# A change to a kernel

A Trainium2 kernel in Tile. Each change is traced through the code before it is run; then its result is given, and at the end why.

## The inputs

From the reference program:

~~~python
D_MODEL = 1024
BATCH = 1
SEQ = 256
DEPTH = 2
HEAD_DIM = 64
CONV_CH = 256
CONV_WIDTH = 31
DSA_HEADS = 6
MOBA_HEADS = 6
DSA_W = DSA_HEADS * HEAD_DIM
MOBA_W = MOBA_HEADS * HEAD_DIM
MIX_W = CONV_CH + DSA_W + MOBA_W
IDX_HEADS = 4
IDX_DIM = 32
DSA_TOPK = 256
DSA_Q_BLOCK = 128
MOBA_BLOCK = 256
MOBA_TOPK = 3
MOBA_Q_BLOCK = 16
ROPE_THETA = 500000.0
ROPE_FRACTION = 4
N_EXPERTS = 16
N_EXPERT_GROUPS = 4
EXPERTS_PER_GROUP = N_EXPERTS // N_EXPERT_GROUPS
TOP_K = 2
D_EXPERT = 256
EPS = 1e-6
IN_SPLITS = (CONV_CH, CONV_CH, DSA_W, HEAD_DIM, HEAD_DIM, IDX_HEADS * IDX_DIM, IDX_DIM, IDX_HEADS, MOBA_W, MOBA_W, MOBA_W)
IN_W = 2 * CONV_CH + DSA_W + 2 * HEAD_DIM + IDX_HEADS * IDX_DIM + IDX_DIM + IDX_HEADS + 3 * MOBA_W
kernel_name = 'hybrid_conv_dsa_moba_moe_block'
F32 = jnp.float32
_drawn_inputs = setup_inputs
def setup_inputs(seed: int = 0) -> dict:
    key = jax.random.key(seed)
    ks = jax.random.split(key, 18)
    def nrm(k, shape, s):
        return jax.random.normal(k, shape, F32) * s
    return {
        'x': nrm(ks[0], (BATCH, SEQ, D_MODEL), 1.0),
        'c': nrm(ks[1], (BATCH, D_MODEL), 1.0),
        'w_ada': nrm(ks[2], (DEPTH, D_MODEL, 6 * D_MODEL), 0.5 * D_MODEL ** -0.5),
        'b_ada': nrm(ks[3], (DEPTH, 6 * D_MODEL), 0.02),
        'g_mix': 1.0 + nrm(ks[4], (DEPTH, D_MODEL), 0.02),
        'w_in': nrm(ks[5], (DEPTH, D_MODEL, IN_W), D_MODEL ** -0.5),
        'w_dw': nrm(ks[6], (DEPTH, CONV_WIDTH, CONV_CH), CONV_WIDTH ** -0.5),
        'b_dw': nrm(ks[7], (DEPTH, CONV_CH), 0.02),
        'ln_conv_g': 1.0 + nrm(ks[8], (DEPTH, CONV_CH), 0.02),
        'ln_conv_b': nrm(ks[9], (DEPTH, CONV_CH), 0.02),
        'w_o': nrm(ks[10], (DEPTH, MIX_W, D_MODEL), MIX_W ** -0.5),
        'g_ffn': 1.0 + nrm(ks[11], (DEPTH, D_MODEL), 0.02),
        'w_router': nrm(ks[12], (D_MODEL, N_EXPERTS), D_MODEL ** -0.5),
        'b_router': nrm(ks[13], (N_EXPERTS,), 0.01),
        'w_gate': nrm(ks[14], (DEPTH, N_EXPERTS, D_MODEL, D_EXPERT), D_MODEL ** -0.5),
        'w_up': nrm(ks[15], (DEPTH, N_EXPERTS, D_MODEL, D_EXPERT), D_MODEL ** -0.5),
        'w_down': nrm(ks[16], (DEPTH, N_EXPERTS, D_EXPERT, D_MODEL), D_EXPERT ** -0.5),
        'g_final': 1.0 + nrm(ks[17], (D_MODEL,), 0.02),
    }
def setup_inputs(seed=0):
    import zlib
    import numpy as np
    out = dict(_drawn_inputs(seed))
    spreads = {}
    factors = {'b_dw': 2.899, 'ln_conv_g': 2.867, 'ln_conv_b': 4.159, 'g_final': 2.876}
    for name, (base, spread) in spreads.items():
        noise = np.random.default_rng([zlib.crc32(name.encode()), seed]).standard_normal(out[name].shape)
        drawn = base * np.exp(spread * noise) if base else spread * noise
        out[name] = __import__('jax').numpy.asarray(drawn.astype(out[name].dtype))
    for name, factor in factors.items():
        out[name] = (out[name] * factor).astype(out[name].dtype)
    return out
~~~

## The kernel

This version passes the check below. Parts that the changes do not touch are left out, as marked.

~~~python
import math
from contextlib import ExitStack
import concourse.bass as bass
import concourse.tile as tile
from concourse import mybir
from concourse._compat import with_exitstack
from concourse.masks import make_identity
F32 = mybir.dt.float32
F32R = mybir.dt.float32r
BF16 = mybir.dt.bfloat16
I32 = mybir.dt.int32
AF = mybir.ActivationFunctionType
OP = mybir.AluOpType
AX = mybir.AxisListType
ET = mybir.EngineType
PSUM = bass.MemoryType.PSUM
P = 128
DM = 1024
KT = DM // P
SEQ = 256
NT = SEQ // P
DEPTH = 2
HD = 64
CONV_CH = 256
CW = 31
NE = 16
FE = 256
CAP = 64
TAKE = (3, 4)
EPS = 1e-6
NEG = -1.0e30
GONE = -3.0e38
RBIG = 1024.0
TOPK = 64
QSCALE = HD ** -0.5
LSCALE = 32 ** -0.5
RING = 14
UNITS = ("sh1", "sc1", "g1", "sh2", "sc2", "g2")
BLK = 32
IXW = 292
IN_PARTS = {"cu": 0, "cg": 256, "d0": 512, "d1": 768, "q0": 1188, "q1": 1444, "m0": 1700, "m1": 1956}
@with_exitstack
def block_kernel(ctx: ExitStack, tc: tile.TileContext, x, c, w_ada, b_ada, g_mix, w_in, w_dw, b_dw, ln_conv_g,
                 ln_conv_b, w_o, g_ffn, w_router, b_router, w_gate, w_up, w_down, g_final, rope, out):
    nc = tc.nc
    V, S, G, T = nc.vector, nc.scalar, nc.gpsimd, nc.tensor
    cp = ctx.enter_context(tc.tile_pool(name="cp", bufs=1))
    ring = ctx.enter_context(tc.tile_pool(name="ring", bufs=RING))
    sm = ctx.enter_context(tc.tile_pool(name="sm", bufs=2))
    ps = ctx.enter_context(tc.tile_pool(name="ps", bufs=8, space=PSUM))
    cnt = [0]
    def bank(shape, dt=F32):
        cnt[0] += 1
        return ps.tile(shape, dt, tag="bank", name=f"bank{cnt[0]}", bufs=8)
    loads, wt, issued, freed = [], {}, [0], [0]
    def pump():
        while issued[0] < len(loads) and issued[0] - freed[0] < RING:
            key, shape, parts = loads[issued[0]]
            t = ring.tile(shape, F32, tag="w", name=f"w{issued[0]}")
            for dst, src in parts(t):
                nc.sync.dma_start(out=dst, in_=src)
            wt[key] = t
            issued[0] += 1
    def done(*keys):
        for key in keys:
            del wt[key]
            freed[0] += 1
        pump()
    def add_ada(l, *names):
        for nm in names:
            for kq in range(4):
                c0 = UNITS.index(nm) * DM
                src = w_ada[l, kq * 256:(kq + 1) * 256, c0:c0 + DM].rearrange("(k p) n -> p k n", p=P)
                loads.append((("ada", l, nm, kq), [P, 2, DM], lambda t, src=src: [(t, src)]))
    def add_win(l, *names):
        for name in names:
            if name == "ix":
                for kh in range(2):
                    rows = w_in[l, kh * 512:(kh + 1) * 512, :].rearrange("(k p) n -> p k n", p=P)
                    loads.append((("win", l, "ix", kh), [P, 4, IXW],
                                  lambda t, r=rows: [(t[:, :, 0:164], r[:, :, 1024:1188]),
                                                     (t[:, :, 164:IXW], r[:, :, 2212:2340])]))
            else:
                src = w_in[l, :, IN_PARTS[name]:IN_PARTS[name] + 256].rearrange("(k p) n -> p k n", p=P)
                loads.append((("win", l, name), [P, KT, 256], lambda t, src=src: [(t, src)]))
    def add_wo(l):
        for kp in (1, 2, 3, 0):
            src = w_o[l, kp * 256:(kp + 1) * 256, :].rearrange("(k p) n -> p k n", p=P)
            loads.append((("wo", l, kp), [P, 2, DM], lambda t, src=src: [(t, src)]))
    def moe_src(l, pr, nm, h, n=2):
        r = slice(h * (DM // n), (h + 1) * (DM // n))
        if nm == "d":
            src = w_down[l, 2 * pr:2 * pr + 2, :, r].rearrange("e (k p) n -> p e k n", p=P)
        else:
            w = w_gate if nm == "g" else w_up
            src = w[l, 2 * pr:2 * pr + 2, r, :].rearrange("e (k p) f -> p e k f", p=P)
        return [src[:, e] for e in range(2)]
    def add_moe(l):
        for pr in range(NE // 2):
            for h in range(4):
                srcs = [moe_src(l, pr, nm, h, 4) for nm in "gu"]
                loads.append((("gu", l, pr, h), [P, 2, 2, 2, FE],
                              lambda t, srcs=srcs: [(t[:, e, :, w], srcs[w][e]) for e in range(2) for w in range(2)]))
            for h in range(2):
                srcs = moe_src(l, pr, "d", h)
                loads.append((("d", l, pr, h), [P, 2, 2, 512],
                              lambda t, srcs=srcs: [(t[:, e], srcs[e]) for e in range(2)]))
    add_ada(0, "sc1", "sh1")
    for l in range(DEPTH):
        add_win(l, "ix", "cu", "cg", "d0", "d1", "q0", "q1")
# ... lines 111 to 118 left out
        if l + 1 < DEPTH:
            add_ada(l + 1, "sh1")
    ident = cp.tile([P, P], F32, name="ident")
    make_identity(nc, ident)
    causal = cp.tile([P, 3 * P], F32, name="causal")
    tri = cp.tile([P, P], BF16, name="tri")
    ones_b = cp.tile([P, P], BF16, name="ones_b")
    V.memset(ones_b, 1.0)
    mean_d = cp.tile([P, P], F32, name="mean_d")
    V.memset(mean_d, 1.0 / DM)
    mean_c = cp.tile([P, P], F32, name="mean_c")
    V.memset(mean_c, 1.0 / CONV_CH)
    iota_s = cp.tile([P, CAP], F32, name="iota_s")
    desc4 = cp.tile([P, 4], F32, name="desc4")
    low4 = cp.tile([P, 4, 4], F32, name="low4")
# ... lines 134 to 136 left out
    sel2 = cp.tile([P, 2], F32, name="sel2")
# ... lines 138 to 140 left out
    sel17 = cp.tile([P, NE + 1], F32, name="sel17")
    msel = cp.tile([P, 32], F32, name="msel")
    V.memset(msel, 0.0)
    V.memset(msel[:, NE:NE + 1], 1.0 / DM)
    eps_t = cp.tile([P, 1], F32, name="eps_t")
    V.memset(eps_t, EPS)
    xT = cp.tile([P, KT, SEQ], F32, name="xT")
    par = cp.tile([P, 60], F32, name="par")
    NR1 = DEPTH * CW * 2
    wdw = cp.tile([P, NR1], F32, name="wdw")
    bada = cp.tile([P, 96], F32, name="bada")
    ropet = cp.tile([P, NT, 48], F32, name="ropet")
    wr = cp.tile([P, KT, 32], F32, name="wr")
    brt = cp.tile([P, NE], F32, name="brt")
    cB = cp.tile([P, KT, 32], F32, name="cB")
    mod = {}
    with tc.tile_pool(name="ini", bufs=1) as ini:
        rows2 = ini.tile([60, P], F32, name="rows2")
# ... lines 159 to 166 left out
        xin = ini.tile([P, NT, DM], F32, name="xin")
        nc.scalar.dma_start(out=xin, in_=x.rearrange("b (t p) d -> p (b t) d", p=P))
        rows3 = ini.tile([96, P], F32, name="rows3")
        nc.scalar.dma_start(out=rows3, in_=b_ada.rearrange("l (k p) -> (l k) p", p=P))
        rows1 = ini.tile([NR1, P], F32, name="rows1")
# ... lines 172 to 178 left out
        for lo in (0, 2 * P):
            G.affine_select(out=causal[:, lo:lo + P], in_=causal[:, lo:lo + P], compare_op=OP.is_ge, fill=NEG,
                            base=0, pattern=[[-1, P]], channel_multiplier=1)
        trif = ini.tile([P, P], F32, name="trif")
        G.memset(trif, 1.0)
        G.affine_select(out=trif, in_=trif, compare_op=OP.is_gt, fill=0.0, base=0, pattern=[[1, P]],
                        channel_multiplier=-1)
        V.tensor_copy(tri, trif)
        G.iota(iota_s, pattern=[[1, CAP]], base=-int(RBIG), channel_multiplier=0,
               allow_small_or_imprecise_dtypes=True)
        G.iota(desc4, pattern=[[-1, 4]], base=4, channel_multiplier=0, allow_small_or_imprecise_dtypes=True)
        V.tensor_add(sel17, ident[:, 0:17], ident[:, 32:49])
        V.tensor_add(sel17, sel17, ident[:, 64:81])
        V.tensor_add(sel17, sel17, ident[:, 96:113])
        V.tensor_scalar(brt, brt, 0.5, None, OP.add)
        pst = bank([P, 384])
        T.transpose(pst[:, 0:60], rows2, ident[:60, :60])
        V.tensor_copy(par, pst[:, 0:60])
        cT = par[:, 44:52]
        cth = sm.tile([P, KT], F32, name="cth")
        S.activation(cth, cT, AF.Tanh, scale=0.5)
        ca = sm.tile([P, KT], F32, name="ca")
        V.scalar_tensor_tensor(out=ca, in0=cth, scalar=1.0, in1=cT, op0=OP.add, op1=OP.mult)
        V.tensor_scalar(cB, ca[:, :, None].to_broadcast([P, KT, 32]), 0.5, None, OP.mult)
        for kp in range(KT // 2):
            pt = bank([P, 2, SEQ])
            for i in range(2):
                for t in range(NT):
                    T.transpose(pt[:, i, t * P:(t + 1) * P], xin[:, t, (2 * kp + i) * P:(2 * kp + i + 1) * P], ident)
            V.tensor_copy(xT[:, 2 * kp:2 * kp + 2, :], pt)
        pst = bank([P, 384])
        T.transpose(pst[:, 128:128 + 96], rows3, ident[:96, :96])
        T.transpose(pst[:, 256:256 + NR1], rows1, ident[:NR1, :NR1])
        V.tensor_copy(bada, pst[:, 128:128 + 96])
        V.tensor_copy(wdw, pst[:, 256:256 + NR1])
    def warm(func, src):
        t = sm.tile([P, 1], F32, name="warm", tag="warm", bufs=2)
        S.activation(t, src[:, 0:1], func, bias=eps_t, scale=0.0)
    class Ada:
        def __init__(self, l, nm):
            self.l, self.nm, self.pa, self.kq = l, nm, None, 0
        def part(self):
# ... lines 221 to 223 left out
            W = wt["ada", self.l, self.nm, kq]
# ... lines 225 to 231 left out
            if self.kq == 4:
                self.ev = sm.tile([P, 512], F32, name="adaev", tag="adaev", bufs=1)
                S.copy(self.ev, self.pa)
        def finish(self):
            l, nm = self.l, self.nm
            pc = bank([P, 4, 2])
            for b in range(4):
                T.matmul(pc[:, b, :], self.ev[:, b * P:(b + 1) * P], sel2, start=True, stop=True)
            t = sm.tile([P, KT], F32, name=f"{nm}_{l}", tag=nm)
            o = 48 * l + 8 * UNITS.index(nm)
            V.tensor_tensor(t.rearrange("p (h b) -> p h b", h=2), pc.rearrange("p b h -> p h b"),
                            bada[:, o:o + 8].rearrange("p (h b) -> p h b", h=2), OP.add)
            if nm in ("sc1", "sc2"):
                gcol = (0 if nm == "sc1" else 16) + 8 * l
                V.scalar_tensor_tensor(out=t, in0=t, scalar=1.0, in1=par[:, gcol:gcol + 8], op0=OP.add, op1=OP.mult)
            mod[nm, l] = t
    class Fill:
        def __init__(self, *units):
            self.steps = []
            for i, (l, nm) in enumerate(units):
                a = Ada(l, nm)
                s = [a.part] * 4
                if i > 0:
                    s.insert(2, prev.finish)
                self.steps += s
                prev = a
            self.steps.append(prev.finish)
        def take(self, n=100):
            while n > 0 and self.steps:
                step = self.steps.pop(0)
                step()
                n -= 1
    class Norm:
        def __init__(self, *tiles):
            self.pn = None
            self.tiles = (lambda: sm.tile([P, SEQ], F32, name="sq", tag="sq", bufs=2), *tiles)
        def add(self, k):
            if self.pn is None:
                self.pn, self.n = bank([P, NT]), 0
            sq = self.tiles[k % len(self.tiles)]()
            S.activation(sq, xT[:, k, :], AF.Square)
            for t in range(NT):
                T.matmul(self.pn[:, t:t + 1], sq[:, t * P:(t + 1) * P], mean_d[:, 0:1],
                         start=(self.n == 0 and t == 0), stop=(self.n == KT - 1 and t == NT - 1),
                         skip_group_check=True)
            self.n += 1
        def rstd(self):
            std = sm.tile([P, NT], F32, name="nstd", tag="std")
            S.activation(std, self.pn, AF.Sqrt, bias=eps_t)
            V.reciprocal(std, std)
            rd = sm.tile([P, NT, P], F32, name="rd", tag="rs", bufs=1)
            for t in range(NT):
                V.tensor_scalar(rd[:, t, :], ident, std[:, t:t + 1], float(DM), OP.mult, OP.mult)
            self.rs = bank([P, SEQ])
            T.matmul(self.rs, mean_d, rd.rearrange("p t n -> p (t n)"), start=True, stop=True)
    class Router:
        def __init__(self, wk, l):
            self.wk = wk
            a2, sh2 = mod["sc2", l], mod["sh2", l]
            self.w = sm.tile([P, KT, 32], F32, name="wrp", tag="wrp", bufs=1)
            V.tensor_tensor(self.w, wr, a2[:, :, None].to_broadcast([P, KT, 32]), OP.mult)
            tb = sm.tile([P, 512], F32, name="tlb", tag="adaev", bufs=1)[:, 0:KT * NE]
            tb = tb.rearrange("p (k e) -> p k e", e=NE)
            V.tensor_tensor(tb, wr[:, :, 0:NE], sh2[:, :, None].to_broadcast([P, KT, NE]), OP.mult)
            self.tl = sm.tile([P, NE], F32, name="tls", tag="tls", bufs=1)
            V.tensor_reduce(self.tl, tb.rearrange("p k e -> p e k"), AX.X, OP.add)
            self.pr = None
        def bias(self):
            pl = bank([P, NE])
            T.matmul(pl, mean_d, self.tl, start=True, stop=True)
            self.lb = sm.tile([P, NE], F32, name="lb", tag="lb", bufs=1)
            S.activation(self.lb, pl, AF.Copy, scale=float(DM))
        def add(self, k):
            if self.pr is None:
                self.pr = bank([P, SEQ])
            if k == KT - 1:
                sq = sm.tile([P, SEQ], F32, name="sq", tag="sq", bufs=2)
            elif k % 2:
                sq = self.wk.tile([P, 2, SEQ], F32, name="sq", tag="t2k", bufs=3)[:, 0, :]
            else:
                sq = self.wk.tile([P, 3 * P], F32, name="sq", tag="sx", bufs=4)[:, 0:SEQ]
            S.activation(sq, xT[:, k, :], AF.Square)
            j = 32 * (k % 4)
            T.matmul(self.pr[j:j + 32, :], self.w[:, k, :], xT[:, k, :], start=(k < 4), stop=False)
            T.matmul(self.pr[j:j + 32, :], msel, sq, start=False, stop=(k >= 4))
    def residual(pa, k, g, norm):
        V.scalar_tensor_tensor(out=xT[:, k, :], in0=pa, scalar=g[:, k:k + 1], in1=xT[:, k, :], op0=OP.mult, op1=OP.add)
        norm.add(k)
    def split(wk, w, shape):
        WH = wk.tile(shape, F32R, name="WH", tag="WH", bufs=4)
        WL = wk.tile(shape, F32R, name="WL", tag="WL", bufs=4)
        S.copy(WH, w)
        G.tensor_tensor(WL, w, WH.bitcast(F32), OP.subtract)
        return WH, WL
    def mixers(big, wk, l, norm):
        a1, sh1 = mod["sc1", l], mod["sh1", l]
        rs = norm.rs
        hH = big.tile([P, KT, SEQ], F32R, name="hH", tag="H")
        hL = big.tile([P, KT, SEQ], F32R, name="hL", tag="L")
        for k in range(KT):
            t = wk.tile([P, SEQ], F32, name="ht", tag="ht")
            V.scalar_tensor_tensor(out=t, in0=xT[:, k, :], scalar=a1[:, k:k + 1], in1=rs, op0=OP.mult, op1=OP.mult)
            S.activation(hH[:, k, :], t, AF.Identity, bias=sh1[:, k:k + 1])
            V.scalar_tensor_tensor(out=hL[:, k, :], in0=t, scalar=sh1[:, k:k + 1], in1=hH[:, k, :].bitcast(F32),
                                   op0=OP.add, op1=OP.subtract)
        QK = big.tile([P, 10, SEQ], F32, name="QK")
        VV = big.tile([P, NT, 7 * HD], F32, name="VV")
        def w_rows(name, k):
            if name == "ix":
                return wt["win", l, "ix", k // 4][:, k % 4:k % 4 + 2, :]
            return wt["win", l, name][:, k:k + 2, :]
        def proj(name, w=256):
# ... lines 344 to 349 left out
            for kh in range(4):
                WH, WL = split(wk, w_rows(name, 2 * kh), [P, 2, w])
                for kk in range(2):
                    k = 2 * kh + kk
                    for t in range(NT):
                        tt = slice(t * P, (t + 1) * P)
                        first = k == 0 and (w > 256 or t == 0)
                        last = k == KT - 1 and (w > 256 or t == NT - 1)
                        T.matmul(pts[t], hH[:, k, tt], WH[:, kk, :], start=first, stop=False)
                        T.matmul(pts[t], hH[:, k, tt], WL[:, kk, :], start=False, stop=False)
                        T.matmul(pts[t], hL[:, k, tt], WH[:, kk, :], start=False, stop=last)
                if name == "ix" and kh % 2 == 1:
                    done(("win", l, "ix", kh // 2))
            if name != "ix":
                done(("win", l, name))
            return pp
        def proj_T(name):
            pp = bank([P, 2, SEQ])
            for kh in range(4):
                WH, WL = split(wk, w_rows(name, 2 * kh), [P, 2, 256])
                for kk in range(2):
                    k = 2 * kh + kk
                    for cc in range(2):
                        cs = slice(cc * P, (cc + 1) * P)
                        T.matmul(pp[:, cc, :], WH[:, kk, cs], hH[:, k, :], start=(k == 0 and cc == 0), stop=False)
                        T.matmul(pp[:, cc, :], WH[:, kk, cs], hL[:, k, :], start=False, stop=False)
                        T.matmul(pp[:, cc, :], WL[:, kk, cs], hH[:, k, :], start=False, stop=(k == KT - 1 and cc == 1))
            done(("win", l, name))
            return pp
        def rope_in_place(buf, c0, nh, dh, half, o):
# ... lines 380 to 384 left out
            ta = wk.tile(shp, F32, name="ropa", tag="ropa", bufs=1)
            tb = wk.tile(shp, F32, name="ropb", tag="ropb", bufs=1)
# ... lines 387 to 391 left out
        def transposes(dst, srcs):
            pt = bank([P, 2, SEQ])
            for i, s in enumerate(srcs):
                for t in range(NT):
                    T.transpose(pt[:, i, t * P:(t + 1) * P], s[:, t, :], ident)
            V.tensor_copy(dst, pt[:, 0:len(srcs), :])
        def t2k(shape, name):
            return wk.tile(shape, F32, name=name, tag="t2k", bufs=3)
        SEG = ((0, P), (P, 3 * P))
        def score_mm(pairs):
            for dst, q, k in pairs:
                T.matmul(dst[:, 0:P], q[:, 0:P], k[:, 0:P], start=True, stop=True)
            for dst, q, k in pairs:
                T.matmul(dst[:, P:3 * P], q[:, P:2 * P], k[:, 0:2 * P], start=True, stop=True)
        def select_keys(iw):
            acc = big.tile([P, 3 * P], F32, name="isc")
            pls = [bank([P, 3 * P]) for _ in range(4)]
            score_mm([(pls[h], QK[32 * h:32 * h + 32, 4, :], QK[32 * h:32 * h + 32, 5, :]) for h in range(4)])
            for h in range(4):
                rl = wk.tile([P, 3 * P], F32, name="rl", tag="sx", bufs=4)
# ... lines 412 to 416 left out
            m8 = sm.tile([P, NT, 8], F32, name="m8", tag="m8")
# ... lines 418 to 425 left out
        class Pair:
            def __init__(self, q, k, va, vb, mask, dst):
                self.a = (q, k, va, vb, mask, dst)
            def score(self):
                q, k, _, _, mask, _ = self.a
                scs = [bank([P, 3 * P]) for _ in range(2)]
                score_mm([(scs[i], q[64 * i:64 * i + 64], k[64 * i:64 * i + 64]) for i in range(2)])
                nm = sm.tile([P, 4], F32, name="nm", tag="nm")
                sums = sm.tile([P, 4], F32, name="sums", tag="sums")
                self.prs = []
                for i in range(2):
                    pr = wk.tile([P, 3 * P], F32, name="pr", tag="sx", bufs=4)
                    for t, (lo, hi) in enumerate(SEG):
                        u = 2 * i + t
                        V.tensor_tensor_reduce(out=pr[:, lo:hi], in0=scs[i][:, lo:hi], in1=mask[:, lo:hi],
                                               scale=-QSCALE, scalar=3.0e38, op0=OP.add, op1=OP.min,
                                               accum_out=nm[:, u:u + 1])
                        S.activation(pr[:, lo:hi], pr[:, lo:hi], AF.Exp, bias=nm[:, u:u + 1], scale=-1.0,
                                     accum_out=sums[:, u:u + 1])
                    self.prs.append(pr)
                V.reciprocal(sums, sums)
                for i in range(2):
                    for t, (lo, hi) in enumerate(SEG):
                        u = 2 * i + t
                        V.tensor_scalar(self.prs[i][:, lo:hi], self.prs[i][:, lo:hi], sums[:, u:u + 1], None, OP.mult)
            def flip(self):
                self.pts = []
                for i in range(2):
                    ptp = bank([P, 3 * P])
                    for b in range(3):
                        T.transpose(ptp[:, b * P:(b + 1) * P], self.prs[i][:, b * P:(b + 1) * P], ident)
                    pT = wk.tile([P, 3 * P], F32, name="pT", tag="pT")
                    if i == 0:
                        S.copy(pT, ptp)
                    else:
                        V.tensor_copy(pT, ptp)
                    self.pts.append(pT)
            def value(self):
                _, _, va, vb, _, dst = self.a
                po = bank([P, SEQ])
                for i, v in enumerate((va, vb)):
                    T.matmul(po[64 * i:64 * i + 64, :], v[0], self.pts[i][:, 0:2 * P], start=True, stop=False)
                for i, v in enumerate((va, vb)):
                    T.matmul(po[64 * i:64 * i + 64, P:2 * P], v[1], self.pts[i][:, 2 * P:3 * P], start=False,
                             stop=True)
                S.copy(yH[:, dst, :], po)
                V.tensor_tensor(yL[:, dst, :], po, yH[:, dst, :].bitcast(F32), OP.subtract)
        def heads(name, nrope, tail=None):
            pp = proj(name)
            pb = t2k([P, NT, 256], "pb")
            if tail is None:
                S.copy(pb, pp)
            else:
                S.copy(pb[:, :, 0:64 * nrope], pp[:, :, 0:64 * nrope])
                S.copy(tail, pp[:, :, 64 * nrope:256])
            rope_in_place(pb, 0, nrope, HD, 8, 0)
            return pb
        def flip2(dst, pb):
            transposes(dst, [pb[:, :, 0:128], pb[:, :, 128:256]])
# ... lines 485 to 490 left out
        ik4 = wk.tile([P, NT, P], F32, name="ik4", tag="kdup", bufs=1)
        V.tensor_copy(ik4.rearrange("p t (r d) -> p t r d", r=4),
                      pi[:, :, None, 128:160].to_broadcast([P, NT, 4, 32]))
        iw = sm.tile([P, NT, 4], F32, name="iw", tag="iw")
# ... lines 495 to 500 left out
        S.activation(sg, pg, AF.Tanh, scale=0.5)
        ca_ = big.tile([P, 2, CW - 1 + SEQ], F32, name="cva")
        V.memset(ca_[:, :, 0:CW - 1], 0.0)
        V.scalar_tensor_tensor(out=ca_[:, :, CW - 1:], in0=sg, scalar=1.0, in1=pu, op0=OP.add, op1=OP.mult)
        vd = [VV[:, t, 0:HD] for t in range(NT)]
        dsa = [Pair(QK[:, i, :], QK[:, 3, :], vd, vd, sel, 2 + i) for i in range(3)]
        blk = []
        for i in range(3):
# ... lines 509 to 513 left out
        kd = wk.tile([P, NT, P], F32, name="kd", tag="kdup", bufs=1)
        V.tensor_copy(kd.rearrange("p t (r d) -> p t r d", r=2), p1[:, :, None, 128:192].to_broadcast([P, NT, 2, HD]))
        p2 = heads("q0", 4)
        flip2(QK[:, 0:2, :], p0)
        p3 = heads("q1", 4)
        transposes(QK[:, 2:4, :], [p1[:, :, 0:128], kd])
        early = Fill((l, "g1"), (l, "sh2"))
        early.take(9)
        flip2(QK[:, 6:8, :], p2)
        dsa[0].score()
        p4 = heads("m0", 4)
        early.take()
        flip2(QK[:, 8:10, :], p3)
        dsa[1].score()
        dsa[0].flip()
        pp = proj("m1")
        yH = big.tile([P, KT, SEQ], F32R, name="yH", tag="H")
        yL = big.tile([P, KT, SEQ], F32R, name="yL", tag="L")
        S.copy(VV[:, :, HD:HD + 256], pp)
        dsa[0].value()
        flip2(QK[:, 4:6, :], p4)
        dsa[1].flip()
        dsa[2].score()
        early = Fill((l, "sc2"))
        early.take(3)
        dsa[1].value()
        early.take(1)
        blk[0].score()
        dsa[2].flip()
        early.take()
        router = Router(wk, l)
        dsa[2].value()
        pos = [bank([P, 2, SEQ]) for _ in range(KT // 2)]
        nk = [0]
        def out_part(k):
            ki = nk[0]
            for n in range(KT):
                if n % 4 == 0:
                    WH, WL = split(wk, wt["wo", l, k // 2][:, k % 2, n * P:(n + 4) * P], [P, 512])
                ns = slice((n % 4) * P, (n % 4 + 1) * P)
                po = pos[n // 2][:, n % 2, :]
                T.matmul(po, WH[:, ns], yH[:, k, :], start=(ki == 0 and n % 2 == 0), stop=False)
                T.matmul(po, WH[:, ns], yL[:, k, :], start=False, stop=False)
                T.matmul(po, WL[:, ns], yH[:, k, :], start=False, stop=(ki == KT - 1 and n % 2 == 1))
            nk[0] += 1
            if k % 2 == 1:
                done(("wo", l, k // 2))
        cy = big.tile([P, 2, SEQ], F32, name="cvy")
        hw = wk.tile([P, 2 * CW], F32, name="hw", tag="hw", bufs=1)
        V.tensor_scalar(hw, wdw[:, l * 2 * CW:(l + 1) * 2 * CW], 0.5, None, OP.mult)
        for cc in range(2):
            bcol = par[:, 32 + 2 * l + cc:33 + 2 * l + cc]
            for tp in range(CW):
                w = hw[:, 2 * tp + cc:2 * tp + cc + 1]
                src = ca_[:, cc, tp:tp + SEQ]
                if tp == 0:
# ... lines 570 to 573 left out
        out_part(2)
        blk[0].flip()
        blk[1].score()
        pm = bank([P, SEQ])
# ... lines 578 to 582 left out
        S.activation(cs, yc, AF.Square)
        router.bias()
        out_part(3)
        blk[0].value()
        blk[1].flip()
        blk[2].score()
        pv = bank([P, SEQ])
        for cc in range(2):
            T.matmul(pv, mean_c, cs[:, cc, :], start=(cc == 0), stop=(cc == 1))
        rsd = wk.tile([P, SEQ], F32, name="rsd", tag="ht")
        S.activation(rsd, pv, AF.Sqrt, bias=eps_t)
        V.reciprocal(rsd, rsd)
        V.tensor_tensor(yc, yc, rsd[:, None, :].to_broadcast([P, 2, SEQ]), OP.mult)
        for cc in range(2):
# ... lines 597 to 599 left out
        S.activation(th, yc, AF.Tanh, scale=0.5)
        V.scalar_tensor_tensor(out=yc, in0=th, scalar=1.0, in1=yc, op0=OP.add, op1=OP.mult)
        S.activation(yH[:, 0:2, :], yc, AF.Copy, scale=0.5)
        V.scalar_tensor_tensor(out=yL[:, 0:2, :], in0=yc, scalar=0.5, in1=yH[:, 0:2, :].bitcast(F32), op0=OP.mult,
                               op1=OP.subtract)
        out_part(4)
        blk[1].value()
        blk[2].flip()
        out_part(5)
        blk[2].value()
# ... lines 610 to 612 left out
        out_part(1)
        warm(AF.Sqrt, th[:, 0, :])
        nxt = Fill((l, "g2"), *(((l + 1, "sc1"),) if l + 1 < DEPTH else ()))
        nxt.take(1)
        for n in range(KT):
            residual(pos[n // 2][:, n % 2, :], n, mod["g1", l], router)
        return router, nxt
    def route(wk, router, xtp, gH, gL, fill):
        def tmp(shape, nm):
            return wk.tile(shape, F32, name=nm, tag=nm, bufs=1)
        part = wk.tile([P, SEQ], F32, name="part", tag="eth", bufs=1)
        V.tensor_copy(part, router.pr)
        fill(0)
        pl = bank([P, NT, NE + 1])
        for t in range(NT):
            T.matmul(pl[:, t, :], part[:, t * P:(t + 1) * P], sel17, start=True, stop=True)
        std = sm.tile([P, NT], F32, name="std", tag="std")
        S.activation(std, pl[:, :, NE], AF.Sqrt, bias=eps_t)
        warm(AF.Tanh, std)
        fill(1)
        rst = sm.tile([P, NT], F32, name="rst", tag="rst")
        V.reciprocal(rst, std)
        lg = tmp([P, NT, NE], "lg")
        for t in range(NT):
# ... lines 637 to 639 left out
        S.activation(aff, lg, AF.Tanh, scale=0.5)
        bi = tmp([P, NT, NE], "bi")
        V.scalar_tensor_tensor(out=bi, in0=aff, scalar=0.5, in1=brt[:, None, :].to_broadcast([P, NT, NE]), op0=OP.mult,
                               op1=OP.add)
# ... lines 644 to 667 left out
        gtr, eql = (wk.tile([P, FE], F32, name=n, tag="eac")[:, 0:8 * 16].rearrange("p (g a b) -> p g a b", g=8, a=4)
# ... lines 669 to 676 left out
        slb = wk.tile([P, NT, NE], BF16, name="slb", tag="slb", bufs=1)
        V.scalar_tensor_tensor(out=slb.rearrange("p t (g e) -> p (t g) e", e=4), in0=ct, scalar=1.5, in1=ingb,
                               op0=OP.is_lt, op1=OP.mult)
        sl = tmp([P, 8, 4], "sl")
        V.scalar_tensor_tensor(out=sl, in0=ct, scalar=1.5, in1=ingb, op0=OP.is_lt, op1=OP.mult)
        fill(2)
        for h in range(2):
            for t in range(NT):
                hs = slice(h * 512, (h + 1) * 512)
                xs = wk.tile([P, 512], F32, name="xs", tag="yf")
# ... lines 687 to 690 left out
        pk = bank([P, NT + 1, NE])
        T.matmul(pk[:, 0, :], tri, slb[:, 0, :], start=True, stop=True)
        T.matmul(pk[:, 1, :], ones_b, slb[:, 0, :], start=True, stop=False)
        T.matmul(pk[:, 1, :], tri, slb[:, 1, :], start=False, stop=True)
        T.matmul(pk[:, 2, :], ones_b, slb[:, 0, :], start=True, stop=False)
        T.matmul(pk[:, 2, :], ones_b, slb[:, 1, :], start=False, stop=True)
        npair = NE // 2
        cnt2 = pk[:, 2, :].rearrange("p (q b) -> p q b", b=2)
        f = tmp([P, npair], "f")
        V.tensor_scalar(f, cnt2[:, :, 0], BLK + 0.5, None, OP.is_lt)
        fi = wk.tile([1, npair], I32, name="fi", tag="fi", bufs=1)
        V.tensor_copy(fi, f[0:1, :])
        fill(3)
        _, fr = nc.values_load_multi_w_load_instructions(fi[0:1, :], engines=(ET.PE,), min_val=0, max_val=1)
        rk = tmp([P, NT, NE], "rk")
        V.scalar_tensor_tensor(out=rk, in0=slf, scalar=-RBIG, in1=pk[:, 0:NT, :], op0=OP.mult, op1=OP.add)
        rk2 = rk.rearrange("p t (q b) -> p t q b", b=2)
        ky = tmp([P, NT, npair, 4], "ky")
        a32 = tmp([P, NT, npair], "a32")
        fb = f[:, None, :].to_broadcast([P, NT, npair])
        V.tensor_scalar(a32, rk2[:, :, :, 0], float(-BLK), None, OP.add)
        dl = tmp([P, NT, npair], "dl")
        V.scalar_tensor_tensor(out=dl, in0=rk2[:, :, :, 1], scalar=float(-2 * BLK), in1=a32, op0=OP.add,
                               op1=OP.subtract)
        V.tensor_tensor(dl, dl, fb, OP.mult)
        V.tensor_tensor(ky[:, :, :, 0], dl, a32, OP.add)
        V.tensor_copy(ky[:, :, :, 1:3], rk2)
        V.tensor_scalar(ky[:, :, :, 3], rk2[:, :, :, 1], float(-BLK), None, OP.add)
        def gates():
            V.tensor_scalar(aff, aff, 0.5, 0.5, OP.mult, OP.add)
# ... lines 721 to 723 left out
            V.tensor_reduce(gsum[:, :, 0], gt, AX.X, OP.add)
            V.reciprocal(gsum, gsum)
            V.tensor_tensor(gt, gt, gsum.to_broadcast([P, NT, NE]), OP.mult)
            gt2 = gt.rearrange("p t (q b) -> p t q b", b=2)
            gy = tmp([P, NT, npair, 4], "gy")
            V.tensor_copy(gy[:, :, :, 1:3], gt2)
            V.tensor_copy(gy[:, :, :, 3], gt2[:, :, :, 1])
            nf = tmp([P, npair], "nf")
            V.tensor_scalar(nf, f, -1.0, 1.0, OP.mult, OP.add)
            V.tensor_tensor(dl, gt2[:, :, :, 1], fb, OP.mult)
            V.tensor_tensor(a32, gt2[:, :, :, 0], nf[:, None, :].to_broadcast([P, NT, npair]), OP.mult)
            V.tensor_tensor(gy[:, :, :, 0], dl, a32, OP.add)
            return gt, gy
        def flags():
            fl = wk.tile([1, 3 * npair + 1], I32, name="flags", tag="flags", bufs=1)
            nb = tmp([P, npair], "nb")
            V.tensor_scalar(nb, f, float(-BLK), None, OP.mult)
            mx = tmp([1, npair], "mx")
            V.tensor_tensor(mx, cnt2[0:1, :, 1], nb[0:1, :], OP.add)
            V.tensor_tensor(mx, mx, cnt2[0:1, :, 0], OP.max)
            for ch in range(3):
                V.tensor_scalar(fl[:, ch * npair + 1:(ch + 1) * npair + 1], mx, CAP * (ch + 1) + 0.5, None, OP.is_gt)
            m1x = tmp([1, 1], "m1x")
            V.tensor_reduce(m1x, mx, AX.X, OP.max)
# ... lines 748 to 750 left out
    def moe(big, wk, l, router, nxt, nnorm):
        a2, sh2 = mod["sc2", l], mod["sh2", l]
        npair = NE // 2
        last = l + 1 == DEPTH
        if last:
            xtok = big.tile([P, NT, DM], F32, name="xtok", tag="X8", bufs=2)
        gH = big.tile([P, NT, DM], F32R, name="gH")
        gL = big.tile([P, NT, DM], F32R, name="gL")
        xtp = {}
        def fill(i):
            if i > 1:
                nxt.take(TAKE[i - 2])
                return
            for t in range(NT):
                pt = bank([P, 512])
                for j in range(4):
                    T.transpose(pt[:, j * P:(j + 1) * P], xT[:, 4 * i + j, t * P:(t + 1) * P], ident)
                if last:
                    V.tensor_copy(xtok[:, t, i * 512:(i + 1) * 512], pt)
                xtp[i, t] = pt
        ky, gates, flags_, rk, fr = route(wk, router, xtp, gH, gL, fill)
        kyf = ky.rearrange("p t q b -> p t (q b)")
        def onehot(key, D, nb, w):
            V.tensor_tensor(D.rearrange("p t (b s) -> p t b s", s=w),
                            iota_s[:, None, None, 0:w].to_broadcast([P, NT, nb, w]),
                            key[:, :, :, None].to_broadcast([P, NT, nb, w]), OP.is_equal)
        def weigh(g, D, GD, nb, w):
            V.tensor_tensor(GD.rearrange("p t (b s) -> p t b s", s=w),
                            D.bitcast(F32).rearrange("p t (b s) -> p t b s", s=w),
                            g[:, :, :, None].to_broadcast([P, NT, nb, w]), OP.mult)
        def onehot_T(GD, np_, DT, gate):
            pt = bank([P, np_, SEQ])
            for pr in range(np_):
                for t in range(NT):
                    T.transpose(pt[:, pr, t * P:(t + 1) * P], GD[:, t, pr * P:(pr + 1) * P], ident)
            V.tensor_scalar(DT, pt, 0.0, None, OP.is_gt)
            V.tensor_reduce(gate, pt, AX.X, OP.add)
        def gather(XT, D, n, kps):
            for kp in kps:
# ... lines 790 to 796 left out
                for i in range(2):
                    k = 2 * kp + i
                    if kp % 2 == 0:
                        S.activation(XT[:, k, :], pg[:, i, :], AF.Identity, bias=sh2[:, k:k + 1], scale=a2[:, k:k + 1])
                    else:
                        V.tensor_scalar(XT[:, k, :], pg[:, i, :], a2[:, k:k + 1], sh2[:, k:k + 1], OP.mult, OP.add)
        def silu_mul(pgu, th, ac):
            S.activation(th, pgu[:, 0, :], AF.Tanh, scale=0.5)
            V.scalar_tensor_tensor(out=ac, in0=th, scalar=1.0, in1=pgu[:, 0, :], op0=OP.add, op1=OP.mult)
            V.scalar_tensor_tensor(out=ac, in0=ac, scalar=0.5, in1=pgu[:, 1, :], op0=OP.mult, op1=OP.mult)
        def blocks(pr):
            return ((0, BLK, bass.ds(fr[pr], 1)), (BLK, BLK, 0), (2 * BLK, 2 * BLK, 1))
        def expert_up(pr, XT, o, th, ac):
            pgu = bank([P, 2, FE])
            pf = pgu.rearrange("p w f -> p (w f)")
            for k in range(KT):
                W = wt["gu", l, pr, k // 2].rearrange("p e k w f -> p e k (w f)")
                for b0, n, e in blocks(pr):
                    T.matmul(pf[b0:b0 + n, :], XT[:, k, o + b0:o + b0 + n], W[:, e, k % 2, :],
                             start=(k == 0), stop=(k == KT - 1))
                if k % 2 == 1:
                    done(("gu", l, pr, k // 2))
            silu_mul(pgu, th, ac)
        def act_T(ac, aT):
            pt = bank([P, 2, P])
            for f in range(2):
                T.transpose(pt[:, f, :], ac[:, f * P:(f + 1) * P], ident)
            V.tensor_copy(aT, pt)
        def put_down(pd, gate, h, Yh, Yl):
# ... lines 826 to 828 left out
            elif last:
                yf = wk.tile([P, 512], F32, name="yf", tag="yf")
# ... lines 831 to 837 left out
        def expert_down(pr, gate, aT, Yh, Yl):
            for h in range(2):
                W = wt["d", l, pr, h]
                pd = bank([P, 512])
                for f in range(2):
                    for b0, n, e in blocks(pr):
                        T.matmul(pd[b0:b0 + n, :], aT[:, f, b0:b0 + n], W[:, e, f, :], start=(f == 0), stop=(f == 1))
                done(("d", l, pr, h))
                put_down(pd, gate, h, Yh, Yl)
        accs = []
        def combine(DT, Yh, Yl, first=False):
            if last:
                for h in range(2):
                    for t in range(NT):
                        if Yl is None:
                            T.matmul(accs[2 * t + h], DT.bitcast(F32)[:, t * P:(t + 1) * P],
                                     Yh[:, h * 512:(h + 1) * 512], start=False, stop=False, skip_group_check=True)
                            continue
                        for z in (Yh, Yl):
                            T.matmul(accs[2 * t + h], DT[:, t * P:(t + 1) * P], z[:, h * 512:(h + 1) * 512],
                                     start=False, stop=False, skip_group_check=True)
                return
            if first:
                accs.extend(bank([P, 2, SEQ]) for _ in range(KT // 2))
            for k in range(KT):
                for zi, z in enumerate((Yh, Yl)):
                    T.matmul(accs[k // 2][:, k % 2, :], z[:, k * P:(k + 1) * P], DT,
                             start=(first and zi == 0 and k % 2 == 0), stop=(zi == 1), skip_group_check=True)
        def act_tiles():
            return (wk.tile([P, FE], F32, name="eth", tag="eth", bufs=1), wk.tile([P, FE], F32, name="eac", tag="eac"))
        def out_tiles(whole=False):
            aT = wk.tile([P, 2, P], F32, name="eaT", tag="eaT", bufs=1)
            if whole:
                return aT, wk.tile([P, DM], F32, name="Yf", tag="Yh"), None
            return aT, wk.tile([P, DM], F32R, name="Yh", tag="Yh"), wk.tile([P, DM], F32R, name="Yl", tag="Yl")
        engs = (ET.PE, ET.Activation, ET.DVE, ET.Pool)
        def extra(pr, ch, tiles):
            x8, oD, oGD, oDT, rc, ogate, th, ac, aT, Yh, Yl = tiles
            oXT, wbuf = x8[:, 0:KT // 2, :].rearrange("p a (b n) -> p (a b) n", b=2), x8[:, KT // 2:, :]
            def fetch(nm, h):
                v = wbuf.rearrange("p (e a) n -> p e a n", e=2)
                for e, src in enumerate(moe_src(l, pr, nm, h, 4)):
                    nc.gpsimd.dma_start(out=v[:, e], in_=src)
                return v
            V.tensor_scalar(rc[:, :, 0], rk[:, :, 2 * pr], float(-CAP * (ch + 1)), None, OP.add)
            V.tensor_scalar(rc[:, :, 1], rk[:, :, 2 * pr + 1], nb[:, pr:pr + 1], float(-CAP * (ch + 1)), OP.add, OP.add)
            onehot(rc, oD, 2, CAP)
            weigh(gt[:, :, 2 * pr:2 * pr + 2], oD, oGD, 2, CAP)
# ... lines 886 to 888 left out
            for w, nm in enumerate("gu"):
                for k in range(KT):
                    if k % 2 == 0:
                        W = fetch(nm, k // 2)
# ... lines 893 to 897 left out
            for h in range(2):
                pd = bank([P, 512])
                for c in range(2):
                    W = fetch("d", 2 * h + c)
# ... lines 902 to 909 left out
        def if_over(pr, ch, tiles):
            o = ch * npair + 1 + pr
            _, more = nc.values_load_multi_w_load_instructions(fl[0:1, o:o + 1], engines=engs, min_val=0, max_val=1)
            with tc.If(more[0]):
                extra(pr, ch, tiles)
        quads = [{} for _ in range(npair // 2)]
        def prep1(q):
            d = quads[q]
            d["D"] = wk.tile([P, NT, 2 * P], F32R, name="D", tag="D")
            onehot(kyf[:, :, 8 * q:8 * q + 8], d["D"], 8, BLK)
        def prep2(q):
            d = quads[q]
            d["GD"] = wk.tile([P, NT, 2 * P], F32, name="GD", tag="GD", bufs=1)
            weigh(gyf[:, :, 8 * q:8 * q + 8], d["D"], d["GD"], 8, BLK)
        def prep3(q):
            d = quads[q]
            d["DT"] = wk.tile([P, 2, SEQ], F32R, name="DT", tag="DT")
            d["gate"] = sm.tile([P, 2], F32, name="gate", tag="gate")
            onehot_T(d["GD"], 2, d["DT"], d["gate"])
        def prep4(q, kps):
            d = quads[q]
            if "XT" not in d:
                d["XT"] = big.tile([P, KT, 2 * P], F32, name="XT", tag="X8", bufs=2)
            gather(d["XT"], d["D"], 2 * P, kps)
# ... lines 934 to 940 left out
        if last:
            dg = wk.tile([P, KT, P], F32, name="dg", tag="Yh")
            g2b = big.tile([P, DM], F32, name="g2b")
            V.tensor_tensor(dg, ident[:, None, :].to_broadcast([P, KT, P]),
                            mod["g2", l][:, :, None].to_broadcast([P, KT, P]), OP.mult)
            for h in range(2):
                pb = bank([P, 512])
                T.matmul(pb, mean_d, dg[:, 4 * h:4 * h + 4, :], start=True, stop=True)
                S.activation(g2b[:, h * 512:(h + 1) * 512], pb, AF.Copy, scale=float(DM))
        prev = None
        for pr in range(npair):
            q = pr // 2
            more = q + 1 < npair // 2
            if last and pr == npair - 1:
                o = big.tile([P, NT, DM], F32, name="o", tag="X8", bufs=2)
                gfb = wk.tile([P, DM], F32, name="gfb", tag="Yl")
                nc.sync.dma_start(out=gfb, in_=bass.AP(tensor=g_final.tensor, offset=g_final.offset,
                                                       ap=[[0, P], [1, DM]]))
            XT, DT, gate = quads[q]["XT"], quads[q]["DT"], quads[q]["gate"]
            th, ac = act_tiles()
            expert_up(pr, XT, (pr % 2) * P, th, ac)
            if pr % 2 == 0 and more:
                prep1(q + 1)
                prep2(q + 1)
            if prev is not None:
                combine(*prev, pr == 1)
            else:
                nxt.take()
            if prev is None and last:
                accs.extend(bank([P, 512]) for _ in range(4))
                for t in range(NT):
                    for h in range(2):
                        T.matmul(accs[2 * t + h], ident, xtok[:, t, h * 512:(h + 1) * 512], start=True, stop=False,
                                 skip_group_check=True)
            aT, Yh, Yl = out_tiles(last and pr == npair - 1)
            act_T(ac, aT)
            if more:
                if pr % 2 == 0:
                    prep3(q + 1)
                prep4(q + 1, range(2 * (pr % 2), 2 * (pr % 2) + 2))
            expert_down(pr, gate[:, pr % 2:pr % 2 + 1], aT, Yh, Yl)
            prev = (DT[:, pr % 2, :], Yh, Yl)
        _, anyov = nc.values_load_multi_w_load_instructions(fl[0:1, 0:1], engines=engs, min_val=0, max_val=1)
        rc = sm.tile([P, NT, 2], F32, name="rc", tag="rc", bufs=1)
        G.memset(rc, 0.0)
        tiles = (big.tile([P, KT, 2 * P], F32, name="ox8", tag="X8", bufs=2),
                 wk.tile([P, NT, 2 * P], F32R, name="oD", tag="D")[:, :, 0:P],
                 wk.tile([P, NT, 2 * P], F32, name="oGD", tag="GD", bufs=1)[:, :, 0:P],
                 wk.tile([P, 2, SEQ], F32R, name="oDT", tag="DT")[:, 0:1, :],
                 rc,
                 sm.tile([P, 1], F32, name="ogate", tag="ogate", bufs=1), *act_tiles(), *out_tiles())
        with tc.If(anyov[0]):
            for p2 in range(npair):
                if_over(p2, 0, tiles)
        combine(*prev)
        warm(AF.Sqrt, rc[:, 0, :])
        if last:
            return accs, gfb, o
        fill = Fill((l + 1, "sh1"))
        fill.take(3)
        for k in range(KT):
            residual(accs[k // 2][:, k % 2, :], k, mod["g2", l], nnorm)
        fill.take(1)
        nnorm.rstd()
        fill.take()
    def finish(wk, accs, gfb, o):
        ss = sm.tile([P, NT, 2], F32, name="ss")
        for h in range(2):
            for t in range(NT):
                hs = slice(h * 512, (h + 1) * 512)
                sq = wk.tile([P, 512], F32, name="fsq", tag="yf")
                S.activation(sq, accs[2 * t + h], AF.Square, accum_out=ss[:, t, h:h + 1])
                V.tensor_tensor(o[:, t, hs], accs[2 * t + h], gfb[:, hs], OP.mult)
        rst = sm.tile([P, NT], F32, name="rst", tag="rst")
        V.tensor_tensor(rst, ss[:, :, 0], ss[:, :, 1], OP.add)
        S.activation(rst, rst, AF.Sqrt, bias=eps_t, scale=1.0 / DM)
        V.reciprocal(rst, rst)
        for t in range(NT):
            for h in range(2):
                hs = slice(h * 512, (h + 1) * 512)
                if h == 0:
                    V.tensor_scalar(o[:, t, hs], o[:, t, hs], rst[:, t:t + 1], None, OP.mult)
                else:
                    S.activation(o[:, t, hs], o[:, t, hs], AF.Copy, scale=rst[:, t:t + 1])
                (nc.sync, nc.scalar)[h].dma_start(out=out[0, t * P:(t + 1) * P, hs], in_=o[:, t, hs])
    norm = Norm()
    with tc.manual_schedule(engines={ET.PE}):
        for k in range(KT):
            norm.add(k)
        fill = Fill((0, "sc1"), (0, "sh1"))
        fill.take(2)
        norm.rstd()
        fill.take()
    for l in range(DEPTH):
        with tc.tile_pool(name=f"mb{l}", bufs=1) as big, tc.tile_pool(name=f"mw{l}", bufs=2) as wk:
            with tc.manual_schedule(engines={ET.PE}):
                router, nxt = mixers(big, wk, l, norm)
        with tc.tile_pool(name=f"eb{l}", bufs=1) as big, tc.tile_pool(name=f"ew{l}", bufs=2) as wk:
            norm = Norm(lambda: wk.tile([P, 512], F32, name="sqy", tag="yf")[:, 0:SEQ])
# ... lines 1040 to 1043 left out
_INS = ['x', 'c', 'w_ada', 'b_ada', 'g_mix', 'w_in', 'w_dw', 'b_dw', 'ln_conv_g', 'ln_conv_b', 'w_o', 'g_ffn',
        'w_router', 'b_router', 'w_gate', 'w_up', 'w_down', 'g_final']
def _rope_tables():
    import numpy as np
    parts = []
    for half in (8, 4):
        inv = np.exp(np.float32(-math.log(500000.0)) * (np.arange(half, dtype=np.float32) * np.float32(2.0)
                                                        / np.float32(2 * half))).astype(np.float32)
        ang = np.arange(SEQ, dtype=np.float32)[:, None] * inv[None, :]
        cos, sin = np.cos(ang).astype(np.float32), np.sin(ang).astype(np.float32)
        parts += [cos, cos, -sin, sin]
    tab = np.concatenate(parts, axis=1)
    return np.ascontiguousarray(tab.reshape(NT, P, -1).transpose(1, 0, 2))
def kernel(**inputs):
# ... lines 1058 to 1062 left out
    for name in _INS:
        a = np.ascontiguousarray(inputs[name])
        arrays[f"in_{name}"] = a
        args.append(nc.dram_tensor(f"in_{name}", a.shape, mybir.dt.from_np(a.dtype), kind="ExternalInput").ap())
    tab = _rope_tables()
    arrays["in_rope"] = tab
    args.append(nc.dram_tensor("in_rope", tab.shape, F32, kind="ExternalInput").ap())
    out = nc.dram_tensor("out_0", (1, SEQ, DM), F32, kind="ExternalOutput").ap()
# ... lines 1071 to 1075 left out
~~~

## The check

Each version is built for the chip and then run in the instruction-level simulator with its race detector on. The run must end, and the outputs must be finite and agree with the reference within bounds. A version can fail by a data race, a semaphore race, a deadlock, NaN or inf, wrong values, a read of memory that it has not written, or a refusal by the build. The simulator fills memory that was never written with NaN and refuses most reads of bytes that still belong to an earlier tile. Tile gives a tile its slot at its first write; tiles of one tag take their slots in the order in which the code first writes them, while other ready work may be reordered; a deadlock over slots is found when the kernel is built.

## Change 1, to the kernel above

~~~diff
--- before.py
+++ after.py
@@ -267,23 +267,15 @@
             self.tiles = (lambda: sm.tile([P, SEQ], F32, name="sq", tag="sq", bufs=2), *tiles)
         def add(self, k):
             if self.pn is None:
-                self.pn, self.n = bank([P, NT]), 0
+                self.pn, self.n = bank([P, SEQ]), 0
             sq = self.tiles[k % len(self.tiles)]()
             S.activation(sq, xT[:, k, :], AF.Square)
-            for t in range(NT):
-                T.matmul(self.pn[:, t:t + 1], sq[:, t * P:(t + 1) * P], mean_d[:, 0:1],
-                         start=(self.n == 0 and t == 0), stop=(self.n == KT - 1 and t == NT - 1),
-                         skip_group_check=True)
+            T.matmul(self.pn, mean_d, sq, start=(self.n == 0), stop=(self.n == KT - 1))
             self.n += 1
         def rstd(self):
-            std = sm.tile([P, NT], F32, name="nstd", tag="std")
-            S.activation(std, self.pn, AF.Sqrt, bias=eps_t)
-            V.reciprocal(std, std)
-            rd = sm.tile([P, NT, P], F32, name="rd", tag="rs", bufs=1)
-            for t in range(NT):
-                V.tensor_scalar(rd[:, t, :], ident, std[:, t:t + 1], float(DM), OP.mult, OP.mult)
-            self.rs = bank([P, SEQ])
-            T.matmul(self.rs, mean_d, rd.rearrange("p t n -> p (t n)"), start=True, stop=True)
+            self.rs = sm.tile([P, SEQ], F32, name="rs", tag="rs", bufs=1)
+            S.activation(self.rs, self.pn, AF.Sqrt, bias=eps_t)
+            V.reciprocal(self.rs, self.rs)
     class Router:
         def __init__(self, wk, l):
             self.wk = wk
@@ -538,8 +530,8 @@
         early.take(3)
         dsa[1].value()
         early.take(1)
+        dsa[2].flip()
         blk[0].score()
-        dsa[2].flip()
         early.take()
         router = Router(wk, l)
         dsa[2].value()
@@ -978,6 +970,9 @@
                 if pr % 2 == 0:
                     prep3(q + 1)
                 prep4(q + 1, range(2 * (pr % 2), 2 * (pr % 2) + 2))
+            if not last and pr == npair - 1:
+                fill = Fill((l + 1, "sh1"))
+                fill.take(1)
             expert_down(pr, gate[:, pr % 2:pr % 2 + 1], aT, Yh, Yl)
             prev = (DT[:, pr % 2, :], Yh, Yl)
         _, anyov = nc.values_load_multi_w_load_instructions(fl[0:1, 0:1], engines=engs, min_val=0, max_val=1)
@@ -992,15 +987,17 @@
         with tc.If(anyov[0]):
             for p2 in range(npair):
                 if_over(p2, 0, tiles)
+        if not last:
+            fill.take(1)
         combine(*prev)
         warm(AF.Sqrt, rc[:, 0, :])
         if last:
             return accs, gfb, o
-        fill = Fill((l + 1, "sh1"))
-        fill.take(3)
+        fill.take(1)
         for k in range(KT):
             residual(accs[k // 2][:, k % 2, :], k, mod["g2", l], nnorm)
-        fill.take(1)
+            if k == 3:
+                fill.take(1)
         nnorm.rstd()
         fill.take()
     def finish(wk, accs, gfb, o):
~~~

### Trace

1. The diff, hunk by hunk.
 - `Norm.add`: `pn` grows from `[P, NT]` to `[P, SEQ]` in one bank. Two column matmuls become one with `mean_d` stationary and `sq` moving, and `skip_group_check` goes.
 - `Norm.rstd`: tile `nstd` (tag "std"), tile `rd` (tag "rs") and the second bank go. `self.rs` is now an `sm` tile `[P, SEQ]`, tag "rs", bufs=1.
 - `mixers`: `dsa[2].flip()` moves ahead of `blk[0].score()`; tags "pT", "sx" and "bank".
 - `moe`, pr loop: for l = 0 and pr = 7, `fill = Fill((l + 1, "sh1"))` and `fill.take(1)` precede `expert_down`.
 - `moe`, tail: one `take(1)` after the `If`, one after `combine` and `warm`, one at k == 3 of the residual loop, then `take()`.

2. Arithmetic of the new norm. `V.memset(mean_d, 1.0 / DM)` makes every entry 1/1024. `mean_d.T @ sq` puts on each of 128 output rows the sum over partitions of sq/1024, for 256 tokens. Trip k = 0 has n = 0, start true; k = 3 has n = 3, neither flag; k = 7 has n = 7 = KT - 1, stop true. After eight trips `pn[m, s]` is the mean of x² over 1024 channels, the same for every m. The old form needed a diagonal and a factor DM to spread the value; the new one is already spread. `S.activation(self.rs, self.pn, AF.Sqrt, bias=eps_t)` and `V.reciprocal` give 1/sqrt(mean + eps). The values agree with the old form up to fp32 rounding.

3. Legality. `pn` is 256 × 4 = 1024 bytes, inside one 2 KiB bank. The moving operand is 256 columns, under 512, and both operands are F32. The slices `sq[:, 0:SEQ]` from the "yf" tile are contiguous. Does one `start` cover everything later accumulated? The Trainium skill's PSUM page says a first matmul clears the bits over the bank and written quadrants; that matmul writes all 128 partitions and all 256 columns, and no other group lives in that bank. Removing `skip_group_check` leaves one ordinary group with one start and one stop over a fixed region, the pattern of `pv` over `cc`.

4. The consumer of `rs`. `rs = norm.rs` feeds `in0=xT[:, k, :], scalar=a1[:, k:k + 1], in1=rs`. It was a PSUM operand and is now SBUF `[P, SEQ]`, same shape. Two SBUF inputs of one vector instruction should start in one quadrant; `xT[:, k, :]`, `a1` and `rs` all start at partition 0. The reciprocal in place has identical source and destination patterns, so no partial overlap arises.

5. Slot of "rs", bufs=1. First write: the initial `norm.rstd()`, read by eight instructions of `mixers` at l = 0. Second write: `nnorm.rstd()` at the end of `moe` with l = 0, far after those reads, so release is met. For l = 1, `moe` returns before any `rstd`. Bytes: `rd` was 2 × 128 × 4 = 1024 and the new tile is 256 × 4 = 1024; no growth. Tag "std" is still created by `route`.

6. The swap in `mixers`. Does `dsa[2].flip` find its inputs? `dsa[2].score()` stands before `early.take(3)`, so `self.prs` exists. "pT" has bufs=2 from the pool: the pair of `dsa[1]` was read by `dsa[1].value()`, which still stands ahead. `dsa[2].flip` writes the next two, read by `dsa[2].value()`, with no other flip between. "sx" has 4: `dsa[2]` holds two and `blk[0]` takes two; flipping first releases two sooner. Banks: `flip` takes 2 and `score` takes 2, while the sc2 `pa` has ended at its fourth part with `S.copy(self.ev, self.pa)`. At most 5 of 8 are live. PE now waits for the `dsa[2]` softmax before the `blk[0]` scores; the softmax needs only earlier scores, so there is delay and no cycle.

7. The name `fill` in `moe`. It is first the function `def fill(i)`, given to `route(..., fill)` as an object before the loop. The later assignment rebinds the local, as the old line `fill = Fill((l + 1, "sh1"))` also did. No printed nested function of `moe` calls `fill` later. For the last layer both new uses sit under `not last` or after `return accs, gfb, o`.

8. Is `wt["ada", 1, "sh1", 0]` present at the first part? `add_ada(l + 1, "sh1")` is the last append for l = 0. Lines 111 to 118 are left out; the expert loads must be among or ahead of them because l = 0 consumes them first. At pr = 7, `expert_up` has called `done` on `("gu", 0, 7, 0..3)`. Outstanding among the expert loads are `("d", 0, 7, 0)` and `("d", 0, 7, 1)`, so `pump` has room for 14 - 2 = 12 further loads: four sh1, two ix, cu, cg, d0, d1, q0, q1. The key exists, since `wt[key] = t` is set in `pump`.

9. Out-of-order release in the ring. `part` is partly left out; if it ends with `done`, sh1 part 0 is freed before the two d tiles. Could the next load wait on something that waits on it? The load issued then needs one slot of 14, and 13 tiles are outstanding, so the slot of sh1 part 0 is available once its matmuls end. Even were the slot that of `d 7,0`, its reader `expert_down(7)` does not depend on that load. The sync queue has the d loads ahead of sh1, so PE order part, then `expert_down`, has both inputs on the way. This closes.

10. The PSUM group `pa` held across the `If`. Live there: `accs` 4 and `pa` 1, leaving 3 banks where the old version left 4. `extra` shows `pd = bank([P, 512])` once per h; `onehot_T` takes one bank. The `gather` banks and the up product are in left-out lines. In the printed parts each bank is read out before the next is essential, so one or two suffice. Inside the loop at pr = 7, `pgu`, the `act_T` bank and `pd` share the other three in turn. Does a start in the branch clear bits of `pa`? No: two live tiles never share a bank and a start clears one bank only. `accs` already stay open across the same branch.

11. Step count of `Fill((1, "sh1"))`: `[part]*4` plus `finish`, five. Takes: pr = 7 one, after the `If` one, after `warm` one, k == 3 one (the fourth part, hence `ev`), final `take()` the finish. `mod["sh1", 1]` is set before `mixers` at l = 1. "adaev" (bufs=1) was last used by sc1, whose finish ran in `nxt.take()` at pr = 0: 10 steps, of which 1 + 3 + 4 were taken earlier. Correctly sequenced.

12. Residual loop banks: `accs` up to 4, `pn` 1, `pa` 1, six in all. At k = 3, `pa` takes its last part while the `pn` group is open in another bank. After the loop `finish` takes `pc`. Within 8. `accs[2]` and `accs[3]` are read after the inserted part, and nothing in that part writes them.

13. Weighing. No step produced a fault. The riskiest new access is the accumulation of `pa` left open over `with tc.If(anyov[0])`; it closes because `accs` 4 plus `pa` 1 leave three of eight banks for a branch whose printed lines take one at a time. The left-out bodies of `extra` and `part` keep some doubt. The forecast is that the version passes.

Verdict before the run: it passes the check (chance of passing: 87 in 100).

### Result

The version deadlocked.

~~~text
DeadlockException: Deadlock detected!
Tile rc_10202 (needed by I-10203, InstMemset from kernel.py::980) is waiting for a slot of tag 'rc' (without tag= or offset=, a tile's tag is its name) of pool 'sm' (bufs=1); all of that tag's slots are held by rc_3222.
Tile bank143_3253 (needed by I-3234, BassTileConditionalBlock from kernel.py::987) is waiting for a slot of tag 'bank' of pool 'ps' (bufs=8); only 5 of that tag's slots are held (by bank100_2460, bank101_2461, bank102_2462, bank140_3180, bank99_2459), but this control-flow block can't start until as many are free as its body uses.
Tile w105_7295 (needed by I-7296, InstDMACopy from kernel.py::61) is waiting for a slot of tag 'w' of pool 'ring' (bufs=14); all of that tag's slots are held by w100_3144, w101_3152, w102_3185, w103_3194, w104_3205, w91_3030, w92_3043, w93_3051, w94_3059, w95_3068, w96_3104, w97_3115, w98_3128, w99_3136.
If the tiles on a line above must be live at the same time, raise bufs= for their tag or give some of them another tag.
  line 1068, in kernel: with tile.TileContext(nc) as tc:
~~~

## Trying a fix

The middle line names the root: the block at 987, `with tc.If(anyov[0])`, starts only when as many banks are free as its body uses, and 5 of 8 are held. bank99 to bank102 are the four `accs`. bank140 is `pa`, taken by `fill.take(1)` at `pr == npair - 1`; bank141 and bank142 are the two `pd` of `expert_down`. `pa` is released only after its fourth part, and PE reaches that part behind the block. The version before the change held 4 and built, so 4 free banks suffice for the body; part of it is left out. The `rc` wait and the `w105` wait in the ring follow from the stalled block. A repair must open `pa` behind the block; the existing post-`If` take already has room for both parts.

~~~diff
--- before.py
+++ after.py
@@ -971,7 +971,4 @@
                     prep3(q + 1)
                 prep4(q + 1, range(2 * (pr % 2), 2 * (pr % 2) + 2))
-            if not last and pr == npair - 1:
-                fill = Fill((l + 1, "sh1"))
-                fill.take(1)
             expert_down(pr, gate[:, pr % 2:pr % 2 + 1], aT, Yh, Yl)
             prev = (DT[:, pr % 2, :], Yh, Yl)
@@ -989,5 +986,6 @@
                 if_over(p2, 0, tiles)
         if not last:
-            fill.take(1)
+            fill = Fill((l + 1, "sh1"))
+            fill.take(2)
         combine(*prev)
         warm(AF.Sqrt, rc[:, 0, :])
~~~

At the block only the four `accs` banks stay live, so 4 are free, as in the passing version. The parts still number four: two before `combine`, one after `warm`, one at `k == 3`, and the last `take()` runs `finish`. Later peaks are `accs` 4, `pn` 1 and `pa` 1, six of eight. Ring order returns to d tiles before sh1. The remaining risk is a second fault hidden in the norm or in the moved flip. Chance of passing: 89 in 100.

The patched version passed the check.

The pass confirms that `pa` held across the `If` blocked the build. With the refusal it also bounds the demand: the block was refused with 3 banks free and is accepted with the four `accs` live, so it needs 4 free banks to start. Which bank numbers are `pa` and `pd` rests on the order of the `bank` calls, partly in left-out lines. The try says that a repair "must open `pa` behind the block", which is too strict: running all four parts and `S.copy(self.ev, self.pa)` ahead of the block would also release the bank. That variant was not run. The patch cures the fault. It gives up running an sh1 part ahead of `expert_down` at `pr == npair - 1`. The second part could instead go after `warm`. The patched version was not run on a chip.

## Why change 1 failed

The message itself states the rule: a control-flow block "can't start until as many are free as its body uses". Everything inside an `If` is scheduled as one unit, so here `pa`, whose remaining parts PE reaches only behind the block, counts against it from the start. Before the change these lines were protected by place: the `Fill` was created after the block, `combine` and `warm`, so no sh1 accumulation was open at the `If`.

On a chip. The build stops while the instructions are being ordered, so no program exists and nothing reaches a chip.

The trace in hindsight. Step 10 went wrong. It counted correctly that `accs` 4 and `pa` 1 leave 3 banks where the old version left 4, then let the branch claim banks one by one: "so one or two suffice". Step 13 repeated the assumption: "a branch whose printed lines take one at a time". Neither asked what has to be free before the block may begin.

The printed code did not give the size of the demand, since the `gather` banks and the up product of `extra` are in left-out lines. It did show the danger: the old 4 free banks were the only number known to suffice, and the change cut it to 3. `pa` could not be freed first, because three of its four parts come after the `If`.

The ring count in step 8 (14 - 2 = 12) stands. Step 9 treats only the ring around `expert_down`, not loads held up by a blocked `If`.

To carry over. When a change leaves a tile live across a Tile `If`, such as an open PSUM accumulation, count the free slots of that tag against what has to be free before the block may begin, which can be more than its body holds at once, and check whether the held slot's release is written after the block. Where the body is partly hidden, the free count of the passing version is known to suffice, and a smaller count is not.
